# A change to a kernel

A Trainium2 kernel in raw Bass. Each change is traced through the code before it is run; then its result is given, and at the end why.

## The inputs

From the reference program:

~~~python
D_MODEL = 1024
BATCH = 1
SEQ = 512
DEPTH = 1
MIX_WIDTH = D_MODEL
ATTN_WIDTH = D_MODEL // 2
GDN_WIDTH = MIX_WIDTH - ATTN_WIDTH
DIFF_HEAD_DIM = 128
DIFF_QK_DIM = DIFF_HEAD_DIM // 2
DIFF_HEADS = ATTN_WIDTH // DIFF_HEAD_DIM
ATTN_BLOCK = 128
GDN_HEAD_DIM = 128
GDN_HEADS = GDN_WIDTH // GDN_HEAD_DIM
CONV_WIDTH = 4
GDN_CHUNK = 64
IN_COLS = 3 * ATTN_WIDTH + 4 * GDN_WIDTH + 2 * GDN_HEADS
N_KEYS = 128
N_EXPERTS = N_KEYS * N_KEYS
PEER_HEADS = 8
PEER_TOPK = 16
PEER_KEY_DIM = 256
PEER_HALF = PEER_KEY_DIM // 2
PEER_BLOCK = 128
MOD_CHUNKS = 6
NORM_EPS = 1e-6
NEG_INF = -1e30
kernel_name = "hymba_diffattn_gdn_peer_layer"
_drawn_inputs = setup_inputs
def setup_inputs(seed: int = 0) -> dict:
    key = jax.random.key(seed)
    ks = jax.random.split(key, 24)
    D = D_MODEL
    def nrm(k, shape, scale):
        return jax.random.normal(k, shape, jnp.float32) * scale
    dt = jnp.exp(jax.random.uniform(ks[10], (DEPTH, GDN_HEADS), jnp.float32,
                                    minval=math.log(1e-3), maxval=math.log(1e-1)))
    return {
        "x": nrm(ks[0], (BATCH, SEQ, D), 1.0),
        "c": nrm(ks[1], (BATCH, D), 1.0),
        "w_mod": nrm(ks[2], (DEPTH, D, MOD_CHUNKS * D), 0.5 * D ** -0.5),
        "b_mod": nrm(ks[3], (DEPTH, MOD_CHUNKS * D), 0.01),
        "pre_mix_gain": 1.0 + nrm(ks[4], (DEPTH, D), 0.02),
        "post_mix_gain": 1.0 + nrm(ks[5], (DEPTH, D), 0.02),
        "pre_ffn_gain": 1.0 + nrm(ks[6], (DEPTH, D), 0.02),
        "post_ffn_gain": 1.0 + nrm(ks[7], (DEPTH, D), 0.02),
        "w_in": nrm(ks[8], (DEPTH, D, IN_COLS), D ** -0.5),
        "conv_w": nrm(ks[9], (DEPTH, CONV_WIDTH, 3 * GDN_WIDTH), CONV_WIDTH ** -0.5),
        "a_log": jnp.log(jax.random.uniform(ks[11], (DEPTH, GDN_HEADS), jnp.float32,
                                             minval=1.0, maxval=16.0)),
        "dt_bias": dt + jnp.log(-jnp.expm1(-dt)),
        "lambda_q1": nrm(ks[12], (DEPTH, DIFF_QK_DIM), 0.1),
        "lambda_k1": nrm(ks[13], (DEPTH, DIFF_QK_DIM), 0.1),
        "lambda_q2": nrm(ks[14], (DEPTH, DIFF_QK_DIM), 0.1),
        "lambda_k2": nrm(ks[15], (DEPTH, DIFF_QK_DIM), 0.1),
        "attn_norm_gain": 1.0 + nrm(ks[16], (DEPTH, DIFF_HEAD_DIM), 0.02),
        "gdn_norm_gain": 1.0 + nrm(ks[17], (DEPTH, GDN_HEAD_DIM), 0.02),
        "w_out": nrm(ks[18], (DEPTH, MIX_WIDTH, D), MIX_WIDTH ** -0.5),
        "w_query": nrm(ks[19], (DEPTH, D, PEER_HEADS * PEER_KEY_DIM), D ** -0.5),
        "sub_keys": nrm(ks[20], (DEPTH, PEER_HEADS, 2, N_KEYS, PEER_HALF), PEER_HALF ** -0.5),
        "expert_down": nrm(ks[21], (DEPTH, N_EXPERTS, D), D ** -0.5),
        "expert_up": nrm(ks[22], (DEPTH, N_EXPERTS, D), D ** -0.5),
    }
def setup_inputs(seed=0):
    import zlib
    import numpy as np
    out = dict(_drawn_inputs(seed))
    spreads = {}
    factors = {'post_ffn_gain': 8.0, 'lambda_q2': 4.591, 'gdn_norm_gain': 3.018}
    for name, (base, spread) in spreads.items():
        noise = np.random.default_rng([zlib.crc32(name.encode()), seed]).standard_normal(out[name].shape)
        drawn = base * np.exp(spread * noise) if base else spread * noise
        out[name] = __import__('jax').numpy.asarray(drawn.astype(out[name].dtype))
    for name, factor in factors.items():
        out[name] = (out[name] * factor).astype(out[name].dtype)
    return out
~~~

## The kernel

This version passes the check below. Parts that the changes do not touch are left out, as marked.

~~~python
import math
from contextlib import ExitStack
import concourse.bass as bass
from concourse import mybir
F32 = mybir.dt.float32
F32R = mybir.dt.float32r
BF16 = mybir.dt.bfloat16
I32 = mybir.dt.int32
U32 = mybir.dt.uint32
ALU = mybir.AluOpType
ACT = mybir.ActivationFunctionType
AX_X = mybir.AxisListType.X
P = 128
D = 1024
SEQ = 512
KD = D // P
NB = SEQ // P
H = 4
HD = 128
QK = 64
CH = 128
NCH = SEQ // CH
CJ = 64
EPS = 1e-6
# ... lines 25 to 31 left out
T_KQ, T_GDN, T_Z, T_OUT, T_QUERY = 8, 12, 24, 28, 36
# ... lines 33 to 38 left out
SPLIT = 2
# ... lines 40 to 51 left out
CELLS = N_TILES * P * TD
SGROUP = 8
# ... lines 54 to 61 stand in the diff
WARM_QUERY = 6
FINISH = (3, 0, 1, 2)
def mod_order(m):
    half, r = divmod(m, 24)
    return (3 * half + r % 2, r // 2) if r < 16 else (3 * half + 2, r - 16)
def build(nc, x, c, mod_tiles, mod_bias_col, gain_cols, in_tiles,
# ... lines 68 to 73 left out
    block_t = nc.dram_tensor("block_t_scratch", (P, 512), F32).ap()
    x1_dram = nc.dram_tensor("x1_scratch", (NB, P, D), F32).ap()
    with ExitStack() as ctx:
        def sem(name):
            return ctx.enter_context(nc.semaphore(name))
        cursor = [17408]
        def at(name, shape, dt, offset=None):
            size = 2 if dt == BF16 else 4
            for n in shape[1:]:
                size *= n
            offset = cursor[0] if offset is None else offset
            cursor[0] = offset + (size + 31) // 32 * 32
            assert cursor[0] <= 229344, (name, cursor[0])
            return nc.alloc_sbuf_tensor_at(name, shape, dt, offset=offset)
# ... lines 88 to 99 left out
        whi = at("whi", [P, SPLIT, D], F32R)
        wlo = at("wlo", [P, SPLIT, D], F32R)
        acts = cursor[0]
        act_hi = at("act_hi", [P, KD, SEQ], F32R)
        act_lo = at("act_lo", [P, KD, SEQ], F32R)
        phase = cursor[0]
# ... lines 106 to 111 stand in the diff
        cursor[0] -= 4 * D * 4
        onat = at("onat", [P, NB, D], F32, cursor[0] - 4 * D * 4)
        xs2 = at("xs2", [P, NB, D], F32, cursor[0] - 4 * D * 4)
        kq = cursor[0]
# ... lines 116 to 120 left out
        zs = at("zs", [P, NB, 512], F32)
        k_at = cursor[0] + 4 * SEQ * 4
        qkvT = at("qkvT", [P, 12, SEQ], F32)
        u = at("u", [P, NB, 512], F32, cursor[0] - 4 * SEQ * 4)
        t_base = cursor[0]
        Tm = at("Tm", [P, NB, 512], F32)
        TT = at("TT", [P, NB, 512], F32)
        PM = at("PM", [P, NB, 512], F32)
        after_t = cursor[0]
        diag = at("diag", [P, NB, P], F32, t_base)
        bias = at("bias", [P, 2, 512], F32, t_base)
# ... lines 132 to 136 left out
        vbeta = at("vbeta", [P, NB, 512], F32, after_t)
        c_row = at("c_row", [P, D], F32, after_t + D * 4)
        masks = at("masks", [P, 10, P], F32)
        state = at("state", [P, 512], F32)
# ... lines 141 to 148 left out
        baw_hi = at("baw_hi", [P, KD, 8], F32R, after_t + 2048)
        baw_lo = at("baw_lo", [P, KD, 8], F32R)
        xij = at("xij", [P, 2, P], I32, after_t)
        whi_x = at("whi_x", [P, 2, D // 2], F32R, k_at - 4 * SEQ * 4)
# ... lines 153 to 162 stand in the diff
        egT = at("egT", [P, NB, 512], F32, kq)
        QKT = at("QKT", [P, NB, 512], F32)
        zeros = vbeta
        carried = vbeta[:, 0, :]
        E = vbeta
# ... lines 168 to 182 left out
        def side(ap, k, odd):
            return ap.rearrange("p (q two b) -> p q two b", two=2, b=2 << k)[:, :, odd, :]
        def odd_T(t):
            return LM[:, t, H * CJ:2 * H * CJ]
# ... lines 187 to 190 left out
        eps_t = small[:, 0:1]
# ... lines 192 to 196 left out
        G_BETA, G_Y, G_AY, G_SP, G_LNB, G_A, G_DEC, G_BEXP, G_LOG = range(9)
        G_C, G_B = G_Y, G_AY
        KSUM_AT, QSUM_AT = 9, 12
# ... lines 200 to 206 stand in the diff
        def g16(i):
            return gsm[:, 16 * i:16 * i + 16]
# ... lines 209 to 213 left out
        def heads(g0):
            return o_ms.rearrange("p (b g) -> p b g", b=NB)[:, :, g0:g0 + 4]
        alog4 = gsm[:, 208:212]
        dt4 = gsm[:, 212:216]
        bank = [ctx.enter_context(nc.psum_tensor(f"bank{i}", [P, 512], F32)) for i in range(8)]
        cursor[0] = phase
# ... lines 220 to 224 left out
        cursor[0] = phase + 64 * 1024
# ... lines 226 to 248 left out
        cursor[0] = phase
# ... lines 250 to 266 left out
        s_raw = [sem(f"raw_landed{i}") for i in range(RAW)]
        s_hi = sem("split_hi_ready")
# ... lines 269 to 275 stand in the diff
        s_c = sem("consts_landed")
        s_hc = sem("head_consts_landed")
        s_modl = [sem(f"mod_then_act_landed{i}") for i in range(4)]
        s_modl += [sem(f"mod_then_gates_landed{i}") for i in range(4)]
        s_modu = sem("mod_used")
# ... lines 281 to 310 left out
        s_ce = sem("q_decays_exp")
        s_zc = sem("z_copied")
# ... lines 313 to 316 left out
        s_mx = sem("attn_max")
        s_ex = sem("attn_exp")
        s_pd = sem("attn_diff")
        s_pt = sem("attn_transposed")
        s_ptc = sem("attn_transposed_copied")
        s_av = sem("attn_values")
        s_oa = sem("attn_out_copied")
# ... lines 324 to 326 left out
        s_de = sem("gdn_decay_exp")
        s_kg = sem("gdn_grams")
        s_tc = sem("inv_T_transpose_copied")
        s_tm = sem("inv_T_updated")
        s_tr = sem("inv_T_transposed")
        s_od = sem("inv_odd_columns_gathered")
        s_lt = sem("L_scaled_then_block_inverses")
        s_blk = sem("blocks_moved")
        s_zt = sem("unit_blocks_then_zeroed_T")
        s_vt = sem("gdn_vk_transposed")
        s_vtd = sem("gdn_qk_and_vk_scaled")
        s_lm = sem("inv_masked")
# ... lines 339 to 344 left out
        s_qg = sem("q_decayed")
# ... lines 346 to 352 stand in the diff
        s_kv = sem("scan_kv")
        s_qkv = sem("scan_outputs")
        s_st = sem("scan_state")
# ... lines 356 to 397 left out
        s_out = sem("out_stored")
# ... lines 399 to 404 stand in the diff
                t = modf[:, m % 8, :]
# ... lines 406 to 408 left out
        l_flat = LT[:].rearrange("p t (h n) -> p (t h) n", h=H)
# ... lines 410 to 415 stand in the diff
            dq = sp.dma_start
            dq(c_row[0:1, :], c.unsqueeze(0)).then_inc(s_crow, 16)
            for b in range(NB):
                dq(xn[:, b, :], x[b]).then_inc(s_x[b], 16)
            for dst, src in [(gaincol[:], gain_cols), (modbcol[:], mod_bias_col), (baw[:], ba_w)]:
                dq(dst, src).then_inc(s_c, 16)
# ... lines 422 to 428 stand in the diff
            def load_raw(n, src, form=None):
                if n >= RAW:
                    sp.wait_ge(s_lo, n - RAW + 1)
                dst = raw[:, n % RAW, :]
                if form is not None:
                    dst = dst.rearrange(form, c=H)
                dq(dst, src).then_inc(s_raw[n % RAW], 16)
# ... lines 436 to 444 left out
            for dst, src in [(mrow[:, 0:48], conv_col),
# ... lines 446 to 449 left out
                dq(dst, src).then_inc(s_hc, 16)
            gate_cells = gate_flat[0:CELLS].rearrange("(p q) -> p q", p=P)
            for n in range(T_KQ, T_OUT):
# ... lines 453 to 460 left out
                if n == FILL_FROM:
                    sp.wait_ge(s_zm, 1)
                for q in range(max(2 * (n - FILL_FROM), 0), min(2 * (n - FILL_FROM) + 2, FILLS)):
                    dq(gate_cells[:, q * NB * SEQ:(q + 1) * NB * SEQ],
                       zeros[:].rearrange("p t n -> p (t n)")).then_inc(s_zst, 16)
            sp.wait_ge(s_lt, NB)
            for b in range(4):
                r = slice(16 * b, 16 * b + 16)
# ... lines 469 to 485 stand in the diff
            for b in range(NB):
                dq(xn[:, b, :], x[b]).then_inc(s_xr, 16)
            for n in range(4):
                load_raw(T_QUERY + n, query_tiles[n])
            for b in range(NB):
                sp.wait_ge(s_x1[b], 1)
                dq(x1_dram[b], xn[:, b, :]).then_inc(s_x1o, 16)
            sp.wait_ge(s_hlo, 2 * KD)
            sp.wait_ge(s_x1o, 16 * NB)
            dq(keys[:], keys_t).then_inc(s_key, 16)
# ... lines 496 to 499 left out
            def down_tiles(t0, count):
                with sp.Fori(0, count // 4) as i:
                    for j in range(4):
                        t = i * 4 + (t0 + j)
                        sp.wait_ge(s_act, t + 1)
                        dq(act_dram[t], aout[:, j % 2, :]).then_inc(s_ast[j % 2], 16)
                        sp.wait_ge(s_lo, t + (T_DOWN + AHEAD - RAW + 1))
                        slot = (T_DOWN + AHEAD + j) % RAW
                        dq(raw[:, slot, :], expert_tiles[t + AHEAD]).then_inc(s_raw[slot], 16)
            def gates_in(t, j):
                dq(a_in[:, j, :], act_dram[t, :, 0:TD]).then_inc(s_ain[j], 16)
# ... lines 511 to 554 left out
        def _(pool):
# ... lines 556 to 572 left out
            def lo(n, j):
                pool.wait_ge(s_hi, n + 1)
                g.tensor_tensor(wlo[:, j % SPLIT, :], raw[:, j % RAW, :],
                                whi[:, j % SPLIT, :].bitcast(F32), ALU.subtract).then_inc(s_lo, 1)
# ... lines 577 to 582 left out
            pool.wait_ge(s_lo, T_KQ)
            lo(T_KQ, T_KQ)
            pool.wait_ge(s_lo, SLOT0 + 1)
            lo(SLOT0 + 1, SLOT0 + 1)
            pool.wait_ge(s_baT, 1)
# ... lines 588 to 620 stand in the diff
                g.tensor_tensor(by_head(carried), by_head(state[:]),
                                g_last[:, 4 * c:4 * c + 4].unsqueeze(2).to_broadcast([P, H, P]),
                                ALU.mult).then_inc(s_car, 1)
            for n in range(T_OUT + 2, T_QUERY):
                pool.wait_ge(s_hi, n + 1)
                h, l = out_weights(n)
                g.tensor_tensor(l[:], raw[:, n % RAW, :].rearrange("p (a n) -> p a n", a=2),
                                h[:].bitcast(F32), ALU.subtract).then_inc(s_lo, 1)
            for n in range(2):
                pool.wait_ge(s_hi, T_QUERY + n + 1)
                g.tensor_tensor(wlo4[:, 2 + n, :], raw[:, (T_QUERY + n) % RAW, :],
                                whi4[:, 2 + n, :].bitcast(F32), ALU.subtract).then_inc(s_lo, 1)
# ... lines 633 to 635 left out
            for n in range(T_DOWN, T_DOWN + POOL_DOWN):
                pool.wait_ge(s_hi, n + 1)
                g.tensor_tensor(wlo4[:, n % WSLOT, :], raw[:, n % RAW, :],
                                whi4[:, n % WSLOT, :].bitcast(F32), ALU.subtract).then_inc(s_lo, 1)
# ... lines 640 to 683 left out
        def _(act):
            sc = nc.scalar
            def hi(n):
                if T_Z <= n < T_OUT:
                    if n == T_Z:
                        for q in range(RAW):
                            raw_wait(act, T_Z + q)
                    act.wait_ge(s_used, n - SPLIT + 1)
                    sc.copy(whi[:, n % SPLIT, :].rearrange("p (k m) -> p k m", k=KD),
                            z_natural[:, :, (n - T_Z) * P:(n - T_Z + 1) * P]).then_inc(s_hi, 1)
                    return
                raw_wait(act, n)
                if n >= T_DOWN or T_QUERY <= n < T_QUERY + 2:
                    sc.copy(whi4[:, n % WSLOT if n >= T_DOWN else 2 + n - T_QUERY, :],
                            raw[:, n % RAW, :]).then_inc(s_hi, 1)
                    return
                if T_QUERY + 2 <= n < T_QUERY + 4:
                    act.wait_ge(s_used, T_QUERY)
                elif n >= SPLIT:
                    act.wait_ge(s_used, n - SPLIT + 1)
                sc.copy(whi[:, n % SPLIT, :], raw[:, n % RAW, :]).then_inc(s_hi, 1)
# ... lines 705 to 724 left out
            def h_made(k):
# ... lines 726 to 732 left out
                sc.activation(wk[:, k % 4, :], bank[0][:] if k == 0 else qkvT[:, k, :], ACT.Identity,
                              bias=bcol[:, 0, k:k + 1], scale=acol[:, 0, k:k + 1]).then_inc(s_hf, 1)
# ... lines 735 to 757 left out
            def shifted(half, buf):
                for k in range(KD + 1):
                    if k < KD and k % 2 == 0:
# ... lines 761 to 764 left out
                        sc.activation(buf[:, k % 4, :], bank[k][:], ACT.Identity,
                                      bias=bcol[:, half, k:k + 1],
                                      scale=acol[:, half, k:k + 1]).then_inc(s_hf, 1)
# ... lines 768 to 779 left out
            def kq_scaled(c, ps):
                dst, scale = (qaT, QK ** -0.5) if c % 2 else (kaT, 1.0)
# ... lines 782 to 791 left out
            def z_copy(n):
                act.wait_ge(s_used, n + 1)
                sc.copy(zs[:, n - T_Z, :], bank[n % 2][:]).then_inc(s_zc, 1)
# ... lines 795 to 804 left out
            sc.activation(g16(G_SP), g16(G_SP), ACT.Ln, bias=1.0).then_inc(s_lame, 1)
            def exps(i):
                act.wait_ge(s_mx, i + 1)
                n = (i % NB + 1) * P
                for m in range(2):
                    last = sc.activation(pr[:, i % 2, m, 0:n], pr[:, i % 2, m, 0:n], ACT.Exp,
                                         bias=asm[:, i % 2, m:m + 1], scale=-1.0,
                                         accum_out=asm[:, i % 2, 4 + m:5 + m])
                last.then_inc(s_ex, 1)
            def copy_t(i):
                act.wait_ge(s_pt, i + 1)
                if i >= 2:
# ... lines 817 to 826 stand in the diff
            for s in range(H * NB):
                n = SLOT0 + s
                if s == H * NB - 1:
                    act.wait_ge(s_oa, QSUM_AT + 1)
# ... lines 831 to 836 stand in the diff
                elif n < T_Z:
# ... lines 838 to 843 left out
                if s in (7, 11):
                    g = (s - 7) // 4
                    c0 = GDN_ORDER[4 * g]
                    act.wait_ge(s_conv, 4 * g + 4)
# ... lines 848 to 854 stand in the diff
                    act.wait_ge(s_silu, g + 1)
                    for c in range(c0, c0 + 4):
                        sc.activation(l2r[:, c, :], qkvT[:, c, :], ACT.Square).then_inc(s_sq, 1)
# ... lines 858 to 861 left out
            for t in range(NB):
                act.wait_ge(s_du[0], t + 1)
                sc.activation(E[:, t, :], E[:, t, :], ACT.Exp).then_inc(s_de, 1)
            act.wait_ge(s_lt, NB)
# ... lines 866 to 874 stand in the diff
                sc.activation(egT[:, t, :], bank[ROW_BANK[t]][:], ACT.Exp).then_inc(s_ce, 1)
            def head_squares(b, g0, junk):
                for g in range(g0, g0 + H):
                    last = sc.activation(junk[:, b, (g % H) * HD:(g % H + 1) * HD],
                                         onat[:, b, g * HD:(g + 1) * HD], ACT.Square,
                                         accum_out=o_ms[:, 8 * b + g:8 * b + g + 1])
                return last
            def copy_p(n):
# ... lines 883 to 886 left out
                if n < 2 * NB:
                    sc.copy(PM[0:CJ, t, 0:H * CJ], bank[t % 2][0:CJ, 0:H * CJ]).then_inc(s_pc, 1)
                else:
                    sc.copy(PM[CJ:P, t, 0:H * CJ], bank[t % 2][CJ:P, 0:H * CJ]).then_inc(s_pc, 1)
            def copy_turned(m):
# ... lines 892 to 914 stand in the diff
                for half in range(2):
                    for t in (2 * half, 2 * half + 1):
# ... lines 917 to 932 stand in the diff
                act.wait_ge(s_gsp, g + 1)
                for half in range(2):
                    last = sc.copy((gate_m, gate_f)[g][:, half * 512:(half + 1) * 512],
                                   bank[GATE_BANK[g] + half][:])
                last.then_inc(s_gate, 1)
            def o_rounded(k):
                if k >= 4:
                    act.wait_ge(s_gz, k - 3)
                    sc.copy(o_hi(k), zs[:, k - 4, :]).then_inc(s_ohi, 1)
                    return
                act.wait_ge(s_oT, k + 1)
                sc.activation(o_hi(k), bank[6 + k % 2][:], ACT.Identity,
                              scale=hgain[:, k // 4:k // 4 + 1]).then_inc(s_ohi, 1)
# ... lines 946 to 948 left out
            for c in range(NCH):
                act.wait_ge(s_qkv, c + 1)
                sc.copy(onat[:, c, 512:1024], bank[2 + c % 2][:]).then_inc(s_oc, 1)
# ... lines 952 to 954 left out
                head_squares(c, H, TT).then_inc(s_osq, 1)
# ... lines 956 to 1091 left out
        def _(pe):
# ... lines 1093 to 1095 left out
            def column_tile(slot, out_bank, h_low=None, whi=whi, wlo=wlo, between=None, at=(2, 4)):
                for k in range(KD):
                    if between is not None and k in at:
                        between(k - at[0])
                    if h_low is not None:
                        pe.wait_ge(s_hlo, h_low + k + 1)
                    w = slice(k * P, (k + 1) * P)
                    mm(out_bank[:], whi[:, slot, w], act_hi[:, k, :], start=(k == 0), stop=False)
                    mm(out_bank[:], whi[:, slot, w], act_lo[:, k, :], start=False, stop=False)
                    last = mm(out_bank[:], wlo[:, slot, w], act_hi[:, k, :], start=False,
                              stop=(k == KD - 1))
                last.then_inc(s_used, 1)
# ... lines 1108 to 1193 left out
            def values(i):
# ... lines 1195 to 1212 left out
                last.then_inc(s_av, 1)
# ... lines 1214 to 1222 left out
            def hs(h):
                return slice(h * HD, (h + 1) * HD)
            def cj(h):
                return slice(h * CJ, (h + 1) * CJ)
            def rows_of(column, t, to):
                for h in range(H):
# ... lines 1229 to 1253 stand in the diff
                if n - 2 < T_GDN:
                    pe.wait_ge(s_kq, H + n - 2 - T_KQ + 1)
                elif n - 2 < T_Z:
                    pe.wait_ge(s_conv, n - 2 - T_GDN + 1)
# ... lines 1258 to 1266 stand in the diff
                    scores(s)
                if 1 <= s <= H * NB:
# ... lines 1269 to 1280 stand in the diff
                last.then_inc(s_kg, 1)
# ... lines 1282 to 1287 stand in the diff
                    pe.wait_ge(s_vtd, 4)
                if t == 3:
                    pe.wait_ge(s_vtd, NB + 3)
                for h in range(H):
                    nc.tensor.transpose(bank[VK_BANK[t]][:, hs(h)], qkvT[:, 8 + h, blk(t)], ident[:])
                for h in range(H):
                    last = nc.tensor.transpose(bank[VK_BANK[t] + 1][:, hs(h)], qkvT[:, 4 + h, blk(t)], ident[:])
                last.then_inc(s_vt, 1)
            def level_p(n):
                k, t = 3 + n // NB, n % NB
                pe.wait_ge(s_lm, n + 1)
                if n < NB:
                    pe.wait_ge(s_blk, T_LOADED)
                    if n == 0:
                        pe.wait_ge(s_vtd, 2)
                else:
                    pe.wait_ge(s_tm, n - NB + 1)
# ... lines 1305 to 1322 stand in the diff
                t = n % NB
                if n < NB:
                    pe.wait_ge(s_od, n + 1)
                else:
                    pe.wait_ge(s_tm, n + 1)
# ... lines 1328 to 1337 left out
            def join_p(t):
                n = 2 * NB + t
                pe.wait_ge(s_tm, NB + t + 1)
# ... lines 1341 to 1345 left out
            def join_t(t):
                pe.wait_ge(s_pc, 2 * NB + t + 1)
                pe.wait_ge(s_tc, NB + t + 1)
                if t < 2:
                    pe.wait_ge(s_tm, 2 * NB + t - 1)
                else:
                    pe.wait_ge(s_td, t - 1)
                for h in range(H):
# ... lines 1354 to 1363 stand in the diff
            level_p(2)
# ... lines 1365 to 1368 left out
            vk_transposes(2)
# ... lines 1370 to 1584 left out
        def _(dve):
            v = nc.vector
            tt, ts, stt = v.tensor_tensor, v.tensor_scalar, v.scalar_tensor_tensor
# ... lines 1588 to 1610 left out
            def mod_tile(m):
                if m == 0:
                    dve.wait_ge(s_cc, 1)
                part, k = mod_order(m)
                t, landed, count = mod_slot(m)
                dve.wait_ge(landed, count)
                v.tensor_tensor_reduce(out=t, in0=t, in1=gate_f[:], scale=1.0, scalar=0.0, op0=ALU.mult,
                                       op1=ALU.add, accum_out=modcol[:, part, k:k + 1]).then_inc(s_modu, 1)
            def mod_columns(half, k0, k1):
                v.drain()
                w = slice(k0, k1)
                tt(bcol[:, half, w], modcol[:, 3 * half, w], modbcol[:, 3 * half, w], ALU.add)
                tt(acol[:, half, w], modcol[:, 3 * half + 1, w], modbcol[:, 3 * half + 1, w], ALU.add)
                v.drain()
                stt(out=acol[:, half, w], in0=acol[:, half, w], scalar=1.0, in1=gaincol[:, half, w],
                    op0=ALU.add, op1=ALU.mult).then_inc(s_cols, 1)
# ... lines 1627 to 1692 left out
            ts(hgain[:, 0:1], hgain[:, 0:1], 1.0 - LAMBDA_INIT, None, ALU.mult)
# ... lines 1694 to 1700 stand in the diff
            dve.wait_ge(s_lame, 1)
            tt(lam[:, 2:3], lam[:, 0:1], lam[:, 1:2], ALU.subtract)
            v.drain()
            ts(lam[:, 2:3], lam[:, 2:3], LAMBDA_INIT, -1.0, ALU.add, ALU.mult)
# ... lines 1705 to 1709 left out
            tt(th(g16(G_Y)), ba[:, :, 4:8], dt4.unsqueeze(1).to_broadcast([P, NB, H]), ALU.add)
# ... lines 1711 to 1716 stand in the diff
            stt(out=g16(G_SP), in0=g16(G_Y), scalar=0.0, in1=g16(G_SP), op0=ALU.max, op1=ALU.add)
# ... lines 1718 to 1721 left out
            def biased(i):
# ... lines 1723 to 1729 left out
                if i >= 2:
                    dve.wait_ge(s_pt, i - 1)
# ... lines 1732 to 1736 left out
                last.then_inc(s_mx, 1)
# ... lines 1738 to 1748 left out
            def attn_out(i):
                h, b = divmod(i, NB)
                dve.wait_ge(s_av, i + 1)
                if i == KSUM_AT:
                    v.tensor_copy(sums, bank[7][:, P:P + 48])
                if i == QSUM_AT:
                    v.tensor_copy(q_sums, bank[7][:, P + 48:P + 64])
                v.tensor_copy(onat[:, b, h * HD:(h + 1) * HD],
                              bank[7][:, 0:HD]).then_inc(s_oa, 1)
# ... lines 1758 to 1766 left out
            def decay_args(out, t, row_bank, mask):
                for h in range(H):
                    w = slice(h * HD, (h + 1) * HD)
# ... lines 1770 to 1773 left out
            v.drain()
# ... lines 1775 to 1804 stand in the diff
            def decayed_qk(t):
                dve.wait_ge(s_ce, t + 1)
                dve.wait_ge(s_kg, NB + t + 1)
                tt(QKT[:, t, :], QKT[:, t, :], bank[QK_BANK[t]][:], ALU.mult).then_inc(s_vtd, 1)
            def masked(n):
                k, t = 3 + n // NB, n % NB
                if n >= NB:
# ... lines 1812 to 1818 stand in the diff
                dve.wait_ge(s_blk, L_LOADED)
                dve.wait_ge(s_zt, 1)
                for k in range(15):
# ... lines 1822 to 1824 left out
                    prod = tprod[:, 0:m * n].rearrange("p (m n) -> p m n", m=m)
                    tt(prod, lblk[:, k, n:16].unsqueeze(2).to_broadcast([P, m, n]),
                       tblk[:, k, 0:n].unsqueeze(1).to_broadcast([P, m, n]), ALU.mult)
                    v.drain()
# ... lines 1829 to 1847 stand in the diff
                tt(by_head(vbeta[:, t, :]), by_head(rows_v[:]), bc(g16(G_BETA), t), ALU.mult)
                tt(by_head(kbeg[:, t, :]), by_head(rows_k[:]), bc(g16(G_BEXP), t), ALU.mult)
                tt(by_head(kdec[:, t, :]), by_head(rows_k[:]), bc(g16(G_DEC), t),
                   ALU.mult).then_inc(s_vtd, 1)
            def updated(n):
# ... lines 1853 to 1855 left out
                tt(even, even, bank[2 + t % 2][:, 0:H * CJ].rearrange("p (q b) -> p q b", b=2 << k),
                   ALU.subtract).then_inc(s_tm, 1)
# ... lines 1858 to 2020 left out
            def merge(b):
# ... lines 2022 to 2037 left out
                junk = cand[:].rearrange("p h n -> p (h n)").rearrange("p (k n) -> p k n", n=P)
# ... lines 2039 to 2235 left out
        "out_tiles": natural_tiles(a["w_out"][0]),
# ... lines 2237 to 2250 left out
~~~

## The check

Each version is built for the chip and then run in the instruction-level simulator with its race detector on. The run must end, and the outputs must be finite and agree with the reference within bounds. A version can fail by a data race, a semaphore race, a deadlock, NaN or inf, wrong values, a read of memory that it has not written, or a refusal by the build. The simulator fills memory that was never written with NaN and refuses most reads of bytes that still belong to an earlier tile. The race detector takes semaphore waits and drains, with what follows from them, as order. Queue order serves between TensorE's matmuls and transposes, except in the row-tile case below; on another engine it does not order a compute instruction's write after an earlier compute instruction's read, whatever the distance. It also counts as data races, when nothing orders them, two engines on one PSUM bank and 32-partition quadrant, reads included; two matmuls from different row tiles of one tiling mode into one bank and quadrant; and two Pool instructions in which different Q7 cores both read or both write the same 16 partitions, the cores being counted from each operand's start partition. A wait on an engine's compute instruction covers its earlier compute instructions. Most reads of SBUF or PSUM bytes last written under another tensor's name are refused, padding included.

## Change 1, to the kernel above

~~~diff
--- before.py
+++ after.py
@@ -54,8 +54,9 @@
 FIRST_PACED, LAST_PACED = 7, 124
 POOL_DOWN = 9
 LAST = 2
-EARLY = 32
-MOD_STEPS = (0, 0, 1, 1, 2, 3, 4, 5)
+EARLY = 30
+MOD_BETWEEN = {1: 33, 2: 35}
+MOD_LAST = {0: 32, 1: 34, 2: 36, 4: 37, 6: 38, 8: 39}
 FILLS, FILL_FROM = 24, 13
 GDN_ORDER = (4, 5, 6, 7, 0, 1, 2, 3, 8, 9, 10, 11)
 WARM = 11
@@ -106,6 +107,7 @@
         xn = at("xn", [P, NB, D], F32)
         LT = at("LT", [P, NB, 512], F32, phase)
         kdec = at("kdec", [P, NB, 512], F32)
+        LMA = at("LMA", [P, NB, H * CJ], F32, cursor[0] - 2 * 512 * 4)
         modx = at("modx", [P, 4, D], F32, phase)
         l2r = at("l2r", [P, 8, SEQ], F32, phase)
         modr = at("modr", [P, 8, D], F32)
@@ -153,10 +155,10 @@
         wlo_x = at("wlo_x", [P, 2, D // 2], F32R)
         whi_y = at("whi_y", [P, 2, D // 2], F32R, k_at + 4 * SEQ * 4)
         wlo_y = at("wlo_y", [P, 2, D // 2], F32R)
-        lblk = at("lblk", [P, 16, 16], F32, after_t - 4096)
-        tblk = at("tblk", [P, 16, 16], F32)
-        ttblk = at("ttblk", [P, 16, 16], F32)
-        tprod = at("tprod", [P, 64], F32)
+        lblk = at("lblk", [P, 16, 16], F32, after_t - 7 * 1024)
+        tblk = at("tblk", [P, 16, 16], F32, after_t - 5 * 1024)
+        ttblk = at("ttblk", [P, 16, 16], F32, after_t - 3 * 1024)
+        tprod = at("tprod", [P, 64], F32, after_t - 1024)
         kbeg = at("kbeg", [P, NB, 512], F32, acts)
         LM = at("LM", [P, NB, 512], F32)
         wT = at("wT", [P, NB, 512], F32, acts + 3 * NB * 512 * 4)
@@ -200,7 +202,8 @@
         L_STORED = 8 * 16
         L_LOADED = L_STORED + 16
         T_STORED = L_LOADED + 2 * 16
-        T_LOADED = T_STORED + 12 * 16
+        T_LOADED = T_STORED + 8 * 16
+        TT_LOADED = 16 + 4 * 16
         ROW_BANK = (2, 3, 4, 5)
         QK_BANK = (6, 7, 4, 5)
         VK_BANK = (2, 0, 6, 6)
@@ -269,7 +272,7 @@
         s_lo = sem("split_lo_ready")
         s_used = sem("split_used")
         s_x = [sem(f"x_landed{b}") for b in range(NB)]
-        s_crow = sem("c_landed")
+        s_crow = sem("c_landed_then_transposed_blocks_landed")
         s_cb = sem("c_broadcast")
         s_dg = sem("inverse_root_diagonals")
         s_rr = sem("inverse_roots")
@@ -346,7 +349,6 @@
         s_car = sem("scan_state_decayed")
         s_osq = sem("gdn_head_squares")
         s_asq = sem("attn_head_squares_then_roots")
-        s_ams = sem("attn_mean_squares_then_inverse_roots")
         s_ona = sem("attn_heads_normed")
         s_wS = sem("scan_wS")
         s_vn = sem("scan_vnew")
@@ -399,6 +401,9 @@
         def mod_slot(m):
             if m < 16:
                 t = modr[:, m % 8, :]
+            elif 36 <= m < 40:
+                home = zs[:] if m < 38 else qkvT[:, 8:12, :]
+                t = home.rearrange("p (a b) n -> p a (b n)", a=2)[:, m % 2, :]
             elif m < 40:
                 t = modx[:, m % 4, :] if m % 8 < 4 else modr[:, m % 4, :]
             else:
@@ -410,6 +415,8 @@
         t_flat = Tm[:].rearrange("p t (h n) -> p (t h) n", h=H)
         l_cells = block_l.rearrange("(b g) (k m) -> b k g m", b=8, k=16)
         t_cells = block_t[:, 0:256].rearrange("(b g) (m n) -> b m g n", b=8, m=16)
+        tt_flat = TT[:].rearrange("p t (h n) -> p (t h) n", h=H)
+        tt_cells = block_t[:, 256:512].rearrange("(b g) (c m) -> b c g m", b=8, c=16)
         block = ctx.enter_context(nc.Block())
         @block.sync
         def _(sp):
@@ -422,7 +429,7 @@
             def load_mod(m):
                 if m == 16:
                     sp.wait_ge(s_xT, KD)
-                if 8 <= m < 40:
+                if 8 <= m < 36:
                     sp.wait_ge(s_modu, m - 7)
                 dst, landed, _ = mod_slot(m)
                 dq(dst, mod_tiles[m]).then_inc(landed, 16)
@@ -469,17 +476,20 @@
                 dq(l_cells[b], l_flat[r, :, r]).then_inc(s_blk, 16)
             sp.wait_ge(s_blk, L_STORED)
             dq(lblk[:], block_l.rearrange("p (k m) -> p k m", k=16)).then_inc(s_blk, 16)
+            sp.wait_ge(s_lo, T_OUT)
+            for n in range(4):
+                load_raw(T_OUT + n, out_tiles[n])
             sp.wait_ge(s_lt, NB + 1)
             dq(block_t.rearrange("p (a k m) -> p a k m", a=2, k=16)[:, 0], tblk[:]).then_inc(s_blk, 16)
             dq(block_t.rearrange("p (a k m) -> p a k m", a=2, k=16)[:, 1], ttblk[:]).then_inc(s_blk, 16)
             sp.wait_ge(s_blk, T_STORED)
             sp.wait_ge(s_zt, 2)
-            for b in range(6):
+            for b in range(4):
                 r = slice(16 * b, 16 * b + 16)
                 dq(t_flat[r, :, r], t_cells[b]).then_inc(s_blk, 16)
-            sp.wait_ge(s_lo, T_OUT)
-            for n in range(4):
-                load_raw(T_OUT + n, out_tiles[n])
+            for q in range(2):
+                b = 2 * q + 1
+                dq(tt_flat[16 * q:16 * q + 16, :, 16 * b:16 * b + 16], tt_cells[b]).then_inc(s_crow, 16)
             for n in range(4, 8):
                 load_raw(T_OUT + n, out_tiles[n])
             sp.wait_ge(s_on, NB)
@@ -588,33 +598,34 @@
             g.memset(zeros[:], 0.0).then_inc(s_zm, 1)
             lo(SLOT0 + 2, SLOT0 + 2)
             lows(SLOT0 + 3, T_Z)
+            pool.wait_ge(s_mx, 13)
             g.memset(tblk[:], 0.0)
             g.drain()
             g.memset(tblk[:].rearrange("p m n -> p (m n)")[:, 0:256:17], 1.0).then_inc(s_zt, 1)
             for n in range(T_Z, T_OUT):
-                if n == T_OUT - 1:
-                    pool.wait_ge(s_pt, H * NB)
-                    g.memset(Tm[:], 0.0)
                 pool.wait_ge(s_hi, n + 1)
                 g.tensor_tensor(wlo[:, n % SPLIT, :].rearrange("p (k m) -> p k m", k=KD),
                                 z_natural[:, :, (n - T_Z) * P:(n - T_Z + 1) * P],
                                 whi[:, n % SPLIT, :].bitcast(F32).rearrange("p (k m) -> p k m", k=KD),
                                 ALU.subtract).then_inc(s_lo, 1)
+            pool.wait_ge(s_pt, H * NB)
+            g.memset(Tm[:], 0.0)
             pool.wait_ge(s_av, H * NB)
-            g.memset(TT[0:CJ, :, :], 0.0).then_inc(s_zt, 1)
-            pool.wait_ge(s_lm, NB)
+            g.memset(TT[:], 0.0)
+            g.memset(PM[:, :, 0:H * CJ], 0.0).then_inc(s_zt, 1)
+            pool.wait_ge(s_lt, NB + 1)
+            for n in range(T_OUT, T_OUT + 2):
+                lo(n, n)
+            for t in range(NB):
+                pool.wait_ge(s_tm, t + 1)
+                g.tensor_copy(odd_T(t).rearrange("p (q b) -> p q b", b=32),
+                              side(Tm[:, t, :], 4, 1)).then_inc(s_od, 1)
             pool.wait_ge(s_kg, 2 * NB)
             pool.wait_ge(s_ce, NB)
             for b in range(NB):
                 q = qkvT[:, 0:H, b * P:(b + 1) * P]
                 last = g.tensor_tensor(q, q, by_head(egT[:, b, :]), ALU.mult)
             last.then_inc(s_qg, 1)
-            for t in range(NB):
-                pool.wait_ge(s_tm, t + 1)
-                g.tensor_copy(odd_T(t).rearrange("p (q b) -> p q b", b=32),
-                              side(Tm[:, t, :], 4, 1)).then_inc(s_od, 1)
-            for n in range(T_OUT, T_OUT + 2):
-                lo(n, n)
             pool.wait_ge(s_uw, NB)
             for c in range(NCH - 1):
                 pool.wait_ge(s_st, c + 1)
@@ -817,10 +828,10 @@
                     act.wait_ge(s_av, i - 1)
                 n = (i % NB + 1) * P
                 sc.copy(pT[:, i % 2, 0:n], bank[6][:, 0:n]).then_inc(s_ptc, 1)
-            def attn_squares(h):
+            def attn_squares(h, junk):
                 act.wait_ge(s_oa, NB * h + NB)
                 for b in range(NB):
-                    last = sc.activation(vbeta[:, h, b * P:(b + 1) * P], onat[:, b, h * HD:(h + 1) * HD], ACT.Square,
+                    last = sc.activation(junk[:, h, b * P:(b + 1) * P], onat[:, b, h * HD:(h + 1) * HD], ACT.Square,
                                          accum_out=o_ms[:, 8 * b + h:8 * b + h + 1])
                 if h == H - 1:
                     last.then_inc(s_asq, 1)
@@ -831,6 +842,8 @@
                     sc.activation(qk_sums, qk_sums, ACT.Ln, bias=eps_t).then_inc(s_l2r, 1)
                     act.wait_ge(s_conv, 12)
                     sc.activation(qkvT[:, 8:12, :], qkvT[:, 8:12, :], ACT.Silu).then_inc(s_silu, 1)
+                if s == 9:
+                    act.wait_ge(s_modu, 40)
                 hi(n + 2)
                 if n < T_GDN:
                     kq_copy(n)
@@ -848,7 +861,9 @@
                     sc.activation(qkvT[:, c0:c0 + 4, :], qkvT[:, c0:c0 + 4, :],
                                   ACT.Silu).then_inc(s_silu, 1)
                     if g == 0:
-                        act.wait_ge(s_modu, 40)
+                        act.wait_ge(s_modu, 36)
+                if s in (9, 10, 14):
+                    attn_squares((0, 1, None, None, None, 2)[s - 9], zs)
                 if s in (8, 11):
                     g = (s - 8) // 3
                     c0 = GDN_ORDER[4 * g]
@@ -866,9 +881,14 @@
             for b in range(4, 8):
                 r = slice(16 * b, 16 * b + 16)
                 nc.scalar.dma_start(l_cells[b], l_flat[r, :, r]).then_inc(s_blk, 16)
+            def attn_copy(i):
+                h, b = divmod(i, NB)
+                act.wait_ge(s_av, i + 1)
+                sc.copy(onat[:, b, h * HD:(h + 1) * HD], bank[7][:, 0:HD]).then_inc(s_oa, 1)
+            hi(T_OUT - 1)
             copy_t(H * NB - 1)
             z_copy(SLOT0 + H * NB)
-            hi(T_OUT - 1)
+            attn_copy(H * NB - 2)
             def c_exps(t):
                 act.wait_ge(s_du[1], t + 1)
                 sc.activation(QKT[:, t, :], QKT[:, t, :], ACT.Exp)
@@ -892,23 +912,31 @@
                 act.wait_ge(s_tr, m + 1)
                 r = slice(0, CJ if m < NB else P)
                 sc.copy(TT[r, m % NB, :], bank[4 + m % 2][r, :]).then_inc(s_tc, 1)
-            for t in range(NB):
-                c_exps(t)
+            c_exps(0)
+            c_exps(1)
+            attn_copy(H * NB - 1)
+            c_exps(2)
+            c_exps(3)
+            attn_squares(H - 1, vbeta)
             z_copy(T_OUT - 2)
-            for h in range(H):
-                attn_squares(h)
+            hi(T_OUT)
+            act.wait_ge(s_zc, 3)
+            sc.activation(zs[:, 0:3, :], zs[:, 0:3, :], ACT.Silu)
             z_copy(T_OUT - 1)
             act.wait_ge(s_blk, T_STORED)
             act.wait_ge(s_zt, 2)
-            tt_flat = TT[:].rearrange("p t (h n) -> p (t h) n", h=H)
-            tt_cells = block_t[:, 256:512].rearrange("(b g) (c m) -> b c g m", b=8, c=16)
-            for q in range(4):
+            for b in range(4, 8):
+                r = slice(16 * b, 16 * b + 16)
+                nc.scalar.dma_start(t_flat[r, :, r], t_cells[b]).then_inc(s_blk, 16)
+            for q in range(2, 4):
                 b = 2 * q + 1
                 nc.scalar.dma_start(tt_flat[16 * q:16 * q + 16, :, 16 * b:16 * b + 16],
-                                    tt_cells[b]).then_inc(s_blk, 16)
-            for b in range(6, 8):
-                r = slice(16 * b, 16 * b + 16)
-                nc.scalar.dma_start(t_flat[r, :, r], t_cells[b]).then_inc(s_blk, 16)
+                                    tt_cells[b]).then_inc(s_crow, 16)
+            hi(T_OUT + 1)
+            act.wait_ge(s_zc, 4)
+            sc.activation(zs[:, 3, :], zs[:, 3, :], ACT.Silu)
+            act.wait_ge(s_asq, 1)
+            sc.activation(heads(0), heads(0), ACT.Sqrt, scale=1.0 / HD, bias=eps_t).then_inc(s_asq, 1)
             for n in range(NB):
                 copy_p(n)
             for k in range(1, 3):
@@ -917,16 +945,8 @@
                         copy_p(k * NB + t)
                     for t in (2 * half, 2 * half + 1):
                         copy_turned((k - 1) * NB + t)
-            hi(T_OUT)
-            hi(T_OUT + 1)
-            act.wait_ge(s_zc, T_OUT - T_Z)
-            sc.activation(zs[:], zs[:], ACT.Silu)
-            act.wait_ge(s_ams, 1)
-            sc.activation(heads(0), heads(0), ACT.Sqrt).then_inc(s_asq, 1)
             for t in range(NB):
                 act.wait_ge(s_uw, t + 1)
-                if t == 0:
-                    act.wait_ge(s_qg, 1)
                 sc.copy(u[:, t, :], bank[2 * (t % 2)][:])
                 sc.copy(wT[:, t, :], bank[2 * (t % 2) + 1][:]).then_inc(s_uwc, 1)
             def gate_copy(g):
@@ -1229,25 +1249,25 @@
                     last = nc.tensor.transpose(
                         to[:, hs(h)], g16(column)[:, 4 * t + h:4 * t + h + 1].to_broadcast([P, P]), ident[:])
                 last.then_inc(s_row, 1)
-            def rows_then_grams(k):
+            def rows_and_grams(k):
                 if k == 0:
                     pe.wait_ge(s_gcol2, 1)
                     pe.wait_ge(s_mx, H * NB)
                     for t in range(NB):
                         rows_of(G_B, t, bank[ROW_BANK[t]])
-                elif k == 4:
+                elif k == 3:
                     for t in range(NB):
                         pe.wait_ge(s_du[0], t + 1)
                         for h in range(H):
                             last = mm(bank[ROW_BANK[t]][:, hs(h)], qkvT[:, 4 + h, blk(t)], qkvT[:, 4 + h, blk(t)],
                                       start=True, stop=True)
                         last.then_inc(s_kg, 1)
+                else:
+                    for t in range(NB):
+                        pe.wait_ge(s_lt, t + 1)
+                        rows_of(G_C, t, bank[ROW_BANK[t]])
             def last_values(k):
                 values(H * NB - 1)
-            def c_rows():
-                for t in range(NB):
-                    pe.wait_ge(s_lt, t + 1)
-                    rows_of(G_C, t, bank[ROW_BANK[t]])
             for s in range(T_OUT - SLOT0):
                 n = SLOT0 + s
                 split_wait(n)
@@ -1258,9 +1278,9 @@
                 else:
                     pe.wait_ge(s_zc, n - 2 - T_Z + 1)
                 if s == H * NB:
-                    column_tile(n % SPLIT, bank[n % 2], between=rows_then_grams, at=(1, 5))
+                    column_tile(n % SPLIT, bank[n % 2], between=rows_and_grams, at=(1, 4, 6))
                 elif s == H * NB + 1:
-                    column_tile(n % SPLIT, bank[n % 2], between=last_values, at=(1,))
+                    column_tile(n % SPLIT, bank[n % 2], between=last_values, at=(3,))
                 else:
                     column_tile(n % SPLIT, bank[n % 2])
                 if s < H * NB:
@@ -1269,12 +1289,9 @@
                     transposes(s - 1)
                 if 2 <= s <= H * NB:
                     values(s - 2)
-                if s == H * NB:
-                    c_rows()
             def qk_products(t):
                 if t == 0:
                     pe.wait_ge(s_oa, H * NB)
-                    pe.wait_ge(s_ce, NB)
                 for h in range(H):
                     last = mm(bank[QK_BANK[t]][:, hs(h)], qkvT[:, 4 + h, blk(t)], qkvT[:, h, blk(t)],
                               start=True, stop=True)
@@ -1282,6 +1299,7 @@
             def vk_transposes(t):
                 if t == 0:
                     pe.wait_ge(s_silu, 3)
+                    pe.wait_ge(s_ce, NB)
                 if t == 1:
                     pe.wait_ge(s_zc, T_OUT - T_Z)
                 if t == 2:
@@ -1305,18 +1323,20 @@
                 if n >= 2:
                     pe.wait_ge(s_pc, n - 1)
                 for h in range(H):
-                    last = mm(bank[t % 2][0:CJ, cj(h)], LM[:, t, cj(h)], side(Tm[:, t, hs(h)], k, 0),
+                    last = mm(bank[t % 2][0:CJ, cj(h)], (LMA if n < NB else LM)[:, t, cj(h)], side(Tm[:, t, hs(h)], k, 0),
                               start=True, stop=True)
                 last.then_inc(s_pp, 1)
             def level_t(n):
                 t = n % NB
                 pe.wait_ge(s_pc, n + 1)
+                if n == 0:
+                    pe.wait_ge(s_crow, TT_LOADED)
                 if n >= NB:
                     pe.wait_ge(s_tc, n - NB + 1)
                 if n >= 2:
                     pe.wait_ge(s_tm, n - 1)
                 for h in range(H):
-                    last = mm(bank[2 + t % 2][:, cj(h)], TT[0:CJ, t, hs(h)], PM[0:CJ, t, cj(h)],
+                    last = mm(bank[2 + t % 2][:, cj(h)], TT[:, t, hs(h)], PM[:, t, cj(h)],
                               start=True, stop=True)
                 last.then_inc(s_tt, 1)
             def t_transposes(n):
@@ -1354,10 +1374,10 @@
                     last = mm(bank[2 + t % 2][0:CJ, h * CJ:(h + 1) * CJ], PM[CJ:P, t, h * CJ:(h + 1) * CJ],
                               TT[CJ:P, t, h * HD + CJ:(h + 1) * HD], start=True, stop=True)
                 last.then_inc(s_tt, 1)
+            vk_transposes(0)
+            vk_transposes(1)
             for t in range(NB):
                 qk_products(t)
-            vk_transposes(0)
-            vk_transposes(1)
             level_p(0)
             level_p(1)
             level_t(0)
@@ -1694,7 +1714,7 @@
             dve.wait_ge(s_baT, 1)
             v.tensor_copy(baT[:], bank[2][0:8, :]).then_inc(s_bac, 1)
             for m in range(24, EARLY):
-                if m == 29:
+                if m == 26:
                     dve.wait_ge(s_lo, SLOT0)
                     weight_low(SLOT0)
                 mod_tile(m)
@@ -1711,6 +1731,8 @@
             v.drain()
             stt(out=g16(G_AY), in0=g16(G_Y), scalar=-1.0, in1=g16(G_Y), op0=ALU.mult,
                 op1=ALU.max).then_inc(s_lam, 1)
+            for m in range(EARLY, 32):
+                mod_tile(m)
             dve.wait_ge(s_lame, 2)
             ts(g16(G_BETA), g16(G_BETA), 1.0, None, ALU.add)
             ts(g16(G_LNB), g16(G_LNB), -1.0, LOG_FLOOR, ALU.mult, ALU.max)
@@ -1775,30 +1797,32 @@
             def decay_rows(t):
                 dve.wait_ge(s_row, t + 1)
                 decay_args(E, t, ROW_BANK[t], M_NOT_AFTER).then_inc(s_du[0], 1)
+            def level_factors(t):
+                dve.wait_ge(s_kg, t + 1)
+                dve.wait_ge(s_de, t + 1)
+                tt(LT[:, t, :], E[:, t, :], bank[ROW_BANK[t]][:], ALU.mult).then_inc(s_lt, 1)
             for s in range(H * NB):
-                if s >= 3:
-                    attn_out(s - 3)
                 if s == H * NB - 1:
                     log_columns()
                 biased(s)
                 if T_GDN <= SLOT0 + s < T_Z:
                     conv(SLOT0 + s - T_GDN)
+                if s in MOD_BETWEEN:
+                    mod_tile(MOD_BETWEEN[s])
                 if s == H * NB - 1:
                     attn_out(s - 2)
                     dve.wait_ge(s_zst, 16 * FILLS)
                     for t in range(NB):
                         decay_rows(t)
+                    for t in range(NB):
+                        level_factors(t)
                 difference(s)
-                for q, at in enumerate(MOD_STEPS):
-                    if at == s:
-                        mod_tile(EARLY + q)
-                        v.drain()
-                if s == MOD_STEPS[-1]:
-                    mod_columns(1, 0, KD)
-            def level_factors(t):
-                dve.wait_ge(s_kg, t + 1)
-                dve.wait_ge(s_de, t + 1)
-                tt(LT[:, t, :], E[:, t, :], bank[ROW_BANK[t]][:], ALU.mult).then_inc(s_lt, 1)
+                if 2 <= s < H * NB - 1:
+                    attn_out(s - 2)
+                if s in MOD_LAST:
+                    mod_tile(MOD_LAST[s])
+                    if MOD_LAST[s] == 39:
+                        mod_columns(1, 0, KD)
             def c_args(t):
                 dve.wait_ge(s_row, NB + t + 1)
                 decay_args(QKT, t, ROW_BANK[t], M_NOT_U).then_inc(s_du[1], 1)
@@ -1812,7 +1836,7 @@
                     dve.wait_ge(s_pp, n - NB + 1)
                 odd = LT[:, t, :].rearrange("p (h q two b) -> p h q two b", h=H, two=2, b=2 << k)
                 pair = side(masks[:, MT + 1 + k, :], k, 1)
-                tt(LM[:, t, 0:H * CJ].rearrange("p (h q b) -> p h q b", h=H, b=2 << k),
+                tt((LMA if n < NB else LM)[:, t, 0:H * CJ].rearrange("p (h q b) -> p h q b", h=H, b=2 << k),
                    odd[:, :, :, 1, :], pair.unsqueeze(1).to_broadcast([P, H, CJ // (2 << k), 2 << k]),
                    ALU.mult).then_inc(s_lm, 1)
             def block_inverses():
@@ -1829,19 +1853,14 @@
                     tt(tblk[:, n:16, 0:n], tblk[:, n:16, 0:n], prod, ALU.subtract)
                 v.drain()
                 v.tensor_copy(ttblk[:], tblk[:].rearrange("p m n -> p n m")).then_inc(s_lt, 1)
-            for t in range(NB):
-                level_factors(t)
-            attn_out(H * NB - 2)
+            v.memset(state[:], 0.0).then_inc(s_st, 1)
             for t in range(NB):
                 c_args(t)
-            attn_out(H * NB - 1)
-            v.memset(state[:], 0.0).then_inc(s_st, 1)
             block_inverses()
-            dve.wait_ge(s_used, T_OUT)
             for t in range(NB):
                 masked(t)
+            dve.wait_ge(s_used, T_OUT)
             dve.wait_ge(s_asq, 1)
-            ts(heads(0), heads(0), 1.0 / HD, EPS, ALU.mult, ALU.add).then_inc(s_ams, 1)
             def scaled_vk(t):
                 dve.wait_ge(s_vt, t + 1)
                 rows_v, rows_k = bank[VK_BANK[t]], bank[VK_BANK[t] + 1]
~~~

### Trace

1. Hunks in order.
   - Constants: `EARLY` becomes 30, with two tables placing modulation tiles 32 to 39.
   - `LMA` is put over the second half of `kdec`.
   - `lblk`, `tblk`, `ttblk` and `tprod` are respaced inside `PM`.
   - `T_LOADED` shrinks, `TT_LOADED` is new on `s_crow`, and `s_ams` is gone.
   - `mod_slot` puts tiles 36 to 39 in `zs` and `qkvT[:, 8:12]`, and `load_mod` drops their `s_modu` wait.
   - SP and ACT share the block DMAs anew.
   - Pool: memsets are widened, and the odd copies go before the q decay.
   - ACT: squares and silu move earlier, two output copies are added, and an `s_qg` wait is removed.
   - PE: rows and grams run inside column tile 25, and `level_t` contracts over 128 rows.
   - DVE: level factors move inside step 15.

2. Step numbering. The calls `z_copy(SLOT0 + H * NB)`, `z_copy(T_OUT - 2)` and `z_copy(T_OUT - 1)`, with one z copy in the loop, give SLOT0 = 9. So s=15 is tile 24, s=16 is 25 and s=18 is 27.

3. Space in `PM`. `PM` starts at after_t-8192 and each t takes 2048 bytes. `lblk` is at offset 1024..2048 (t=0, columns 256:512), `tblk` at 3072..4096, `ttblk` at 5120..6144, `tprod` at 7168..7424. The memset `PM[:, :, 0:H * CJ]` covers 0..1024 of each t, so it touches none of them. The next name, `kbeg`, has an explicit offset. What older occupant makes `pool.wait_ge(s_mx, 13)` the right guard for `tblk` stands in lines left out.

4. Modulation order. DVE uses 24..29, then 30 and 31, then 32 (s=0), 33 and 34 (s=1), 35 and 36 (s=2), 37 (s=4), 38 (s=6), 39 (s=8). The order is ascending, so `s_modu` counts match tile numbers. At s=7 ACT waits for 36, which covers 32..35 in `modx`, exactly the 16 KiB of `l2r`. At s=9 `act.wait_ge(s_modu, 40)` precedes the squares into `zs`. Conv tile 8, the first to write `qkvT[:, 8]`, is at s=11. Dropped drains: `mod_columns` starts with `v.drain()`, so the column sums are complete before being read.

5. Semaphores of tiles 36 to 39. Could load 36 raise the same landing semaphore as tile 28 before DVE has waited for 28? `8 <= m < 36` leaves only the wait of load 35, `s_modu` 28, directly in front. ACT's `G_SP` work follows `s_lam`, which follows tile 29, so a load behind a raw slot freed at s=0 would be ordered after tiles 28 and 29. Which semaphore is chosen and where the loads are issued are in left-out lines; this stays open.

6. PE step 16. `between(k - at[0])` with at=(1, 4, 6) passes 0, 3 and 5: B rows, grams, C rows. The C rows wait for `s_lt`, from `level_factors` inside DVE s=15, which wait for `s_kg` (argument 3, earlier in this tile) and `s_de` (ACT exps after its loop). Those exps need `s_du[0]` from `decay_rows`, placed before. `difference(15)` comes after, and `transposes(15)` follows the column tile. No cycle appears. Banks 2 to 5 are overwritten by C rows only after the `s_lt` reads.

7. Attention outputs. DVE does 0..13: s-2 after `difference(s)` through s=14, then 13 at s=15. ACT does 14 and 15. `attn_squares` at s=9, 10 and 14 wait for `s_oa` 4, 8 and 12, from DVE s=5, 9 and 13. The DVE side of s=13 needs the exponentials of s=13, which ACT issues in that earlier step if lines 838-843 hold them. `attn_copy(15)` needs `last_values`, whose transpose copy ACT makes earlier. The head of `values` is left out, but single bank 7 requires output 14 to be copied first, and `attn_copy(14)` precedes.

8. Junk buffers. `zs[:, 0:3]` is written as junk on ACT, then by `z_copy`, which waits for `s_used`; the ACT–DVE–PE chain of later steps orders the two writes. `vbeta[:, 3]` is written after `act.wait_ge(s_lt, NB)`, so DVE has read `E`. Zero-fill DMAs were awaited through `s_zst`.

9. Block DMAs. `s_blk` gets 4 from SP and 4 from ACT: 8×16, as `T_LOADED` says. `s_crow` had 16, plus two and two: 16 + 64. Both queues wait for `s_zt` 2, whose Pool increment follows the memsets of `Tm`, `TT` and `PM`. `level_t(0)` waits for `TT_LOADED`, and later `level_t` calls follow in PE order.

10. `level_t` over 128 rows. `TT` and `PM` rows 64..127 hold memset zeros. `copy_p` for n<8 writes only 0:CJ, and `copy_turned` for m<4 likewise. Rows CJ:P of `PM` change only for n>=8, after `join_p` has waited for `s_tm`, so the zeros hold while used.

11. `LMA`. Rows t=0,1 lie in `kdec[:, 2]`, rows 2,3 in `kdec[:, 3]`. `scaled_vk(2)` waits for `s_vt` 3; `vk_transposes(2)` is issued after `level_p(0)`, `(1)` and `(2)`, so those reads are over. The placing of `level_p(3)` before the transposes for t=3 is in left-out lines.

12. Banks after the reorder. `vk_transposes(0)` now waits for `s_ce` NB, and `qk_products` follow it on PE, so banks 2 to 5 are free. Banks 6 and 7 are freed by `s_oa` 16, since ACT copies `pT` earlier.

13. Output weights. SP waits for `s_lo` 28 before `load_raw(28..31)`, so all four z tiles have been read by Pool, and by ACT through `s_hi`. `hi(28)` waits for `s_used` 27 and `hi(29)` for 28. Pool waits for `s_lt` NB+1, which needs `s_zt` 1 and the `lblk` load, neither behind Pool's wait.

14. Removed `s_ams`. DVE's scaling becomes `scale=1.0 / HD, bias=eps_t` in the Sqrt, ordered by `s_asq` 1 and signalled as 2. The silu of `zs` still precedes that signal. Any other use of the name is not visible.

15. Removed `act.wait_ge(s_qg, 1)`. `u` is `qkvT[:, 8:12]` and `wT` the upper half of `act_lo`; Pool's decay touches `qkvT[:, 0:H]` and `egT`, so the ACT copies overlap nothing. The scan on PE reads the decayed q. From chunk 1 it could be reached through `s_car` and the state; for chunk 0 an own `s_qg` wait is needed, because `s_od` is now raised before the decay. The scan's waits are left out, so no fault can be shown.

16. Weighing. No printed line gives a failure. The open places are steps 5 and 15, either of which could make a semaphore or data race. The riskiest new access is the squares into `zs` over modulation tiles 36 and 37, closed by `act.wait_ge(s_modu, 40)`. A pass is forecast with modest confidence.

Verdict before the run: it passes the check (chance of passing: 57 in 100).

### Result

The version failed with a semaphore race.

~~~text
SemaphoreRace: SP (I-262) increments semaphore 121:mod_then_gates_landed0 from 64 to 80 and is not ordered after DVE (I-7376)'s wait for it >= 64, which can be met by SP (I-243) (incremented it to 64) and also by this update: on hardware the wait may pass after either.
~~~

## Trying a fix

Step 5 left this open. Semaphore 121, `mod_then_gates_landed0`, likely serves tiles 28 and 36: DVE (I-7376) waits for 64, and SP (I-262) raises it to 80. `8 <= m < 36` removed the only order; the landing wait added for tiles 36 to 39 restores it without a wait for DVE.

~~~diff
--- before.py
+++ after.py
@@ -433,4 +433,6 @@
                     sp.wait_ge(s_modu, m - 7)
                 dst, landed, _ = mod_slot(m)
+                if 36 <= m < 40:
+                    sp.wait_ge(landed, 16 * (m // 8))
                 dq(dst, mod_tiles[m]).then_inc(landed, 16)
             def load_raw(n, src, form=None):
~~~

SP now sees 64 on each of the four landing semaphores before it issues tiles 36 to 39. The increment to 80 is therefore ordered after all increments that DVE's wait for 64 counts, which makes it safe. SP waits only for its own earlier loads, so no cycle can form. The risks are a different semaphore assignment in left-out `mod_slot` lines and a hidden second fault, such as the q decay of step 15 or an older occupant of `zs`. Chance of passing: 66 in 100.

The patched version passed the check.

The run confirms that a wait for 64 before loads 36 to 39 ends the race; it was not run on a chip. The patch cures the fault and keeps the dropped `s_modu` wait dropped. SP, and with it every DMA that it issues later, now waits until the earlier load on each of these semaphores has landed. That `mod_slot` uses one semaphore for tiles eight apart was guessed, since its lines are left out; the message's 64 and 80 and the pass agree with it. No other printed place needs mending.

## Why change 1 failed

The rule that decides: for a wait for at least a count, an increment that it did not count is safe if ordered after the wait or after the increments that it counted. Before the change `sp.wait_ge(s_modu, m - 7)` gave the first order. The new homes in `zs` and `qkvT[:, 8:12, :]` removed the overwrite of a used slot, not the sharing of the semaphore.

The Trainium skill's page on DMA gives the reason: two DMAs in flight on one semaphore can fill a count before the earlier one has landed, seen on trn2 in one test program. A chip could thus multiply a partly landed tile 28; not run.

The trace in hindsight. Step 5 reached the place and then left it. It counted correctly that only "`s_modu` 28, directly in front" remained, one short of the 29 that covers tile 28. It then noted that a load "behind a raw slot freed at s=0" would be ordered through `s_lam`, and left the point open. No printed line puts load 36 behind such a slot.

Printed code pointed the other way. `s_modl` has eight semaphores, and the removed wait `m - 7` asks exactly for the tile eight earlier. The diff gave tiles 36 to 39 new buffers but no new semaphores. A removed wait with no printed replacement should have outweighed that possibility.

Step 16 listed step 5 among the open places that could make a semaphore race, yet forecast a pass and called the squares into `zs` the riskiest access. `act.wait_ge(s_modu, 40)` does close those, but it orders DVE's reads before ACT, not the load against DVE's earlier wait.

The code in which step 15 suspected a missing `s_qg` wait is the same in the patched version, so the check found no fault there.

To carry over. When a DMA's destination is moved so that a pacing wait looks needless, check whether its completion semaphore is still shared with an earlier DMA. Before the next increment is issued, either the wait for that earlier count must have passed or the increments that it counts must be known to have arrived.
